# A change to a kernel

A Trainium2 kernel in raw Bass. Each change is traced through the code before it is run; then its result is given, and at the end why.

## The inputs

From the reference program:

~~~python
D_MODEL = 1024
BATCH = 1
SEQ = 256
DEPTH = 1
HEAD_DIM = 64
N_HEADS_A = 8
N_KV_A = 2
GQA_GROUP = N_HEADS_A // N_KV_A
N_HEADS_B = 8
WIDTH_A = N_HEADS_A * HEAD_DIM
WIDTH_B = N_HEADS_B * HEAD_DIM
KV_WIDTH_A = N_KV_A * HEAD_DIM
IN_WIDTH = WIDTH_A + 2 * KV_WIDTH_A + 3 * WIDTH_B
D_FF = 2816
CONV_WIDTH = 3
GRID_W = 64
ROPE_THETA = 10000.0
ROPE_AXIS_DIM = HEAD_DIM // 2
Q_BLOCK = 128
DIL_BLOCK = 64
DILATED_PATTERNS = ((128, 1), (512, 4), (2048, 16))
NORM_EPS = 1e-6
NEG_INF = -1e30
DEPTH_2 = 2
CTX_LEN = 256
ATT_HEADS = 8
ATT_HEAD_DIM = 64
ATT_QK_DIM = ATT_HEADS * 2 * ATT_HEAD_DIM
ATT_V_DIM = ATT_HEADS * 2 * ATT_HEAD_DIM
ROPE_BASE = 10000.0
ROPE_PAIRS = ATT_HEAD_DIM // 4
SSD_D_INNER = 2 * D_MODEL
SSD_HEAD_DIM = 64
SSD_HEADS = SSD_D_INNER // SSD_HEAD_DIM
SSD_GROUPS = 8
SSD_STATE = 128
SSD_CONV = 5
SSD_CHUNK = 128
SSD_CONV_DIM = SSD_D_INNER + 2 * SSD_GROUPS * SSD_STATE
D_FF_2 = 4 * D_MODEL
N_BRANCH = 2
N_MOD = 6
_drawn_inputs = setup_inputs
def setup_inputs(seed=0):
    out = dict(first_inputs(seed))
    for name, value in second_inputs(seed + 1).items():
        if name != "x":
            out[name + "_2"] = value
    return out
def setup_inputs(seed=0):
    import zlib
    import numpy as np
    out = dict(_drawn_inputs(seed))
    spreads = {}
    factors = {'conv_b': 4.52,
     'norm_mix_g_2': 4.553,
     'conv_b_2': 8.0,
     'ssd_d_2': 8.0,
     'ssd_norm_g_2': 7.683,
     'lambda_q1_2': 4.79,
     'lambda_k1_2': 8.0,
     'lambda_q2_2': 8.0,
     'lambda_k2_2': 8.0,
     'attn_subln_g_2': 8.0}
    for name, (base, spread) in spreads.items():
        noise = np.random.default_rng([zlib.crc32(name.encode()), seed]).standard_normal(out[name].shape)
        drawn = base * np.exp(spread * noise) if base else spread * noise
        out[name] = __import__('jax').numpy.asarray(drawn.astype(out[name].dtype))
    for name, factor in factors.items():
        out[name] = (out[name] * factor).astype(out[name].dtype)
    return out
~~~

## The kernel

This version passes the check below. Parts that the changes do not touch are left out, as marked.

~~~python
from contextlib import ExitStack, contextmanager
import numpy as np
import concourse.bass as bass
from concourse import mybir
F32 = mybir.dt.float32
F32R = mybir.dt.float32r
ALU = mybir.AluOpType
ACT = mybir.ActivationFunctionType
AX = mybir.AxisListType
P = 128
SEQ = 256
T = 2 * SEQ
D = 1024
KT = D // P
# ... lines 15 to 66 left out
class Counts:
    def __init__(self, eng):
        self.eng, self.n, self.i, self.per = eng, {}, None, {}
    def skip(self, sem, k=1):
# ... lines 71 to 76 left out
    def made(self, sem, k=1):
        self.skip(sem, k)
        return sem, k
    def need(self, sem, k=1):
        self.skip(sem, k)
        return sem, self.value(sem)
    def sofar(self, sem):
        return sem, self.value(sem)
# ... lines 85 to 96 left out
def two_blocks(nc, a, const, out):
    with ExitStack() as ctx:
        def sb(name, shape):
            return ctx.enter_context(nc.sbuf_tensor(name, shape, F32))
        def sem(name):
            return ctx.enter_context(nc.semaphore(name))
# ... lines 103 to 120 left out
        R = ctx.enter_context(nc.sbuf_tensor("rounded", [P, n_work], F32R))
# ... lines 122 to 146 left out
                n_rows += m
                k += m
        flat1 = "(a b) -> a b"
        flat2 = "l (a b) -> (l a) b"
        for name in ("norm1_g", "norm2_g", "conv_b", "c_ctx_2", "final_norm_g_2", "outa_norm_g", "outb_norm_g"):
            vector(name, a[name].rearrange(flat1, b=P))
        vector("conv_w", a["conv_w"].rearrange(flat2, b=P))
        for name in ("c_2", "ada_b_2", "norm_mix_g_2", "norm_mlp_g_2", "ssd_norm_g_2", "attn_subln_g_2"):
            vector(name, a[name].rearrange(flat2, b=P))
        vector("conv_w_2", a["conv_w_2"].rearrange("l t (a b) -> (l t a) b", b=P))
        vector("conv_b_2", a["conv_b_2"].rearrange(flat2, b=P))
        for name in ("qa_norm_g", "qb_norm_g", "ka_norm_g", "kb_norm_g"):
            rows[name] = n_rows
            n_rows += 1
        n_stage = -(-n_rows // P)
        vstage = view(big2, 0, n_stage, P)
        V = sb("V", [P, n_rows])
        def col(name, j=0):
            return V[:, rows[name] + j:rows[name] + j + 1]
        def dcol(name, j, i):
            return V[:, bass.ds(i + (rows[name] + j), 1)]
        lam_in = sb("lam_in", [P, LAYERS, 4, HD])
        lam_s = sb("lam_s", [P, 3 * LAYERS * 2])
        neg_lam = sb("neg_lam", [P, LAYERS])
        head_in = sb("head_in", [P, LAYERS, 5 * SSD_HEADS])
        neg_a = sb("neg_a", [P, LAYERS, 2 * SSD_HEADS])
        cact = sb("cact", [P, KT, 32])
        ctan = sb("ctan", [P, KT, 2])
        craw = sb("craw", [P, KT, 2])
        mod = sb("mod", [P, N_MOD, 2])
        mod_in = sb("mod_in", [P, N_MOD, 2])
        ctanh_b = sb("ctanh_b", [P, T])
        amix = sb("amix", [P, KT, 2])
        amlp = sb("amlp", [P, KT, 2])
        hgate = sb("hgate", [P, KT, 2])
        eps = sb("eps", [P, 1])
        stat = sb("stat", [P, 256])
        by_head = sb("by_head", [P, TT, 7 * SSD_HEADS])
        dt, dta, wst = (by_head[:, :, n * 64:(n + 1) * 64] for n in range(3))
        of_group = sb("of_group", [P, TT, 7, GH])
        edec = sb("edec", [P, TT, 192])
        rms = ctanh_b[:, :]
        rstd = by_head[:, :, :].rearrange("p t n -> p (t n)")[:, 0:T]
        xin = view(mid_o, 0, TT, D)
        const_loaded, tables_loaded, x_loaded, vec_loaded, small_loaded = map(
            sem, ("const_loaded", "tables_loaded", "x_loaded", "vec_loaded", "small_loaded"))
        slot_loaded = [sem(f"slot_loaded{s}") for s in range(SLOTS)]
        mod_ready = sem("mod_ready")
        mod_copied = sem("mod_copied")
        mod_turned = sem("mod_turned")
        mod_read = sem("mod_read")
        tile_ready = sem("tile_ready")
        act_freed = sem("act_freed")
        dve_freed = sem("dve_freed")
        turned = sem("turned")
        turned_freed = sem("turned_freed")
        fence = sem("fence")
        act_step = sem("act_step")
        dve_step = sem("dve_step")
        pool_step = sem("pool_step")
        squares, mean_sq, rms_ready, scaled, shifted = map(
            sem, ("squares", "mean_sq", "rms_ready", "scaled", "shifted"))
        vec_ready, lam_sum, lam_exp, cond_tanh, cond_ready, mods_ready = map(
            sem, ("vec_ready", "lam_sum", "lam_exp", "cond_tanh", "cond_ready", "mods_ready"))
        head_sq, head_ms, head_rms, head_normed, rot_ready, rot_done = map(
            sem, ("head_sq", "head_ms", "head_rms", "head_normed", "rot_ready", "rot_done"))
        s_ready, max_ready, p_ready, a_ready, t_ready, at_ready, o_ready, o_done = map(
            sem, ("s_ready", "max_ready", "p_ready", "a_ready", "t_ready", "at_ready", "o_ready", "o_done"))
        y_summed, tok_rms, tok_scaled = map(sem, ("y_summed", "tok_rms", "tok_scaled"))
        conv_mid, taps_done, gate_act = map(sem, ("conv_mid", "taps_done", "gate_act"))
        dt_abs, dt_exp, dt_one, dt_ln, dta_ready, dec_ready, dec_exp = map(
            sem, ("dt_abs", "dt_exp", "dt_one", "dt_ln", "dta_ready", "dec_ready", "dec_exp"))
        conv_tanh, chan_ready, z_tanh = map(sem, ("conv_tanh", "chan_ready", "z_tanh"))
        tok_turned, tok_ready, cb_ready, cb_masked, seg_in, seg_ready, e_ready, dtu_ready, m_ready = map(
            sem, ("tok_turned", "tok_ready", "cb_ready", "cb_masked", "seg_in", "seg_ready", "e_ready",
                  "dtu_ready", "m_ready"))
        xw_ready, xd_ready, st_ready, hin_ready, y_ready, y_done = map(
            sem, ("xw_ready", "xd_ready", "st_ready", "hin_ready", "y_ready", "y_done"))
        split_ready = sem("split_ready")
        round_ready = sem("round_ready")
        hi_ready = sem("hi_ready")
        lo_ready = sem("lo_ready")
        put_aside = sem("put_aside")
        taken_back = sem("taken_back")
        relu_ready, squared = map(sem, ("relu_ready", "squared"))
        gated, out_ready, stored = map(sem, ("gated", "out_ready", "stored"))
        slab_loaded, slab_freed, slab_used, first_slab = [], [], [], {}
        mods_after = [(0, 2, 4, 6), (0, 2)]
        def part_of_slab(at, n, kt, width):
            return view(R, at[n % len(at)], kt, width)
        def lo_slab(s, kt, width):
            return view(R, AT["ring"] + s * SLAB, kt, width)
        x_aside, merged_aside = (nc.dram_tensor(name, (P, KT * T), F32, kind="Internal").ap()
                                 for name in ("x_aside", "merged_aside"))
        def aside(buf, cols):
            return buf[:, 0:KT * cols].rearrange("p (k n) -> p k n", k=KT)
        block = ctx.enter_context(nc.Block())
        def tiles(w):
            return w.rearrange("(k p) n -> p k n", p=P)
        w_in, w_out, w_up, w_down = (tiles(a[n]) for n in ("w_in", "w_out", "w_up", "w_down"))
        def of_layer(name, l):
            return tiles(a[name][l])
        def slot(s, kt, width):
            return ring[:, s, 0:kt * width].rearrange("p (k n) -> p k n", k=kt)
        raw1 = view(big1, 0, 14, SEQ)
        sq1 = view(big2, 0, 14, SEQ)
        v1 = view(mid_v, 0, LT, 640)
        rot1 = view(big1, 14 * SEQ, 3, 2 * SEQ)
        o1 = view(mid_o, 0, LT, D)
        mix1 = view(mid_a, 0, KT, SEQ)
        cv1 = view(big2, 0, 2, 2, SEQ)
        qT = [view(big1, 0, KT, T), view(big1, 0, KT, SEQ)]
        kT = view(big1, KT * T, KT, T)
        v2 = view(mid_v, 0, TT, D)
        rot2 = edec[:, :, :].rearrange("p t n -> p (t n)")[:, 0:2 * SEQ].rearrange("p (a b) -> p a b", a=2)
        mod_rows = rot2
        o2 = view(mid_o, 0, TT, D)
        prob = view(big2, 0, 2, 2 * T)
        amat = view(big2, 4 * T, 2, T)
        amatT = view(big2, 6 * T, 2, T)
        atmp = view(big2, 8 * T, 2, T)
        yg = view(big2, 0, TT, SSD_IN)
        junk = view(mid_v, 0, SSD_IN)
        squares_out = lam_in[:, 0, :, :].rearrange("p a b -> p (a b)")
        merged = [view(mid_a, 0, KT, T), view(mid_a, 0, KT, SEQ)]
        gs = view(big2, KT * T, KT, T)
        def slabs_at(*names):
            return [AT[name] + n * SLAB for name in names for n in range(2)]
        mix_at = [slabs_at("big2"), slabs_at("big2") + [AT["mid_a"] + SLAB, AT["big1"] + SLAB]]
        gate_at = [slabs_at("big2"), slabs_at("big2") + [AT["big1"] + 2 * SLAB, AT["big1"] + 3 * SLAB]]
        mlp_at = [slabs_at("mid_o"), slabs_at("mid_o", "mid_a")]
        h_hi, h_lo = view(R, AT["mid_o"], KT, T), view(R, AT["big2"] + KT * T, KT, T)
        def by_layer(name, tiles_n, at=0):
            return [view(R, AT[name] + at, tiles_n, T), view(R, AT[name] + at, tiles_n, SEQ)]
        att_hi, att_lo = by_layer("big1", KT), by_layer("big1", KT, KT * T)
        y_hi = by_layer("big1", YT)
        def y_lo(l, f):
            cols = T if l == 0 else SEQ
            return view(R, (AT["mid_v"] if f < KT else AT["mid_a"]) + f % KT * cols, cols)
        hs_hi, hs_lo = view(R, AT["mid_o"], KT, T), view(R, AT["hT"], KT, T)
        def group_hi(s, q):
            return AT["ring"] + s * SLAB + SLAB // 2 if q < 2 else AT["xT"] + (q - 2) * SLAB
        back = [view(mid_o, 0, KT, T), view(mid_o, 0, KT, SEQ)]
        merged_hi, merged_lo = by_layer("hT", KT), by_layer("mid_o", KT)
        hm_hi = [view(R, AT["mid_v"], KT, T), view(R, AT["mid_v"], KT, SEQ)]
        hm_lo = view(R, AT["hT"], KT, T)
        ffn_hi, ffn_lo = view(R, AT["big1"], FFT, SEQ), view(R, AT["big2"] + 8 * SEQ, FFT, SEQ)
        up_at, up_rest_at, down_at = slabs_at("mid_o"), slabs_at("mid_a"), slabs_at("mid_a", "mid_o")
        hid_hi, hid_lo = ([view(R, AT[big], YT, T), view(R, AT[big], HIDT, SEQ)] for big in ("big1", "big2"))
        chans = [[view(mid_a, 4 * T * (n ^ l), 4, T) for n in range(2)] for l in range(LAYERS)]
        at = 9 * P
        ctanh = [K[:, at:at + T], ctanh_b[:, :]]
        sz = [view(big1, 7168, TT, GW), view(K, at + 4 * SEQ, TT, GW)]
        xtok = view(big1, 0, TT, GW)
        btok = view(big1, 1024, TT, P)
        cb_lo = view(big1, 1536, TT, P)
        cb_up = view(big1, 2048, TT, P)
        seg_f = view(big1, 2560, 2, GH, P)
        seg_b = view(big1, 3584, 2, GH, P)
        ex = view(big1, 4608, 2, GH * P)
        dt_lo = view(big1, 5632, GH, P)
        dt_up = view(big1, 6144, 2, GH * P)
        xw = view(mid_v, 0, 6, GW)
        hin = view(mid_v, 1536, 6, GW)
        ys = view(mid_v, 3072, GW)
        yi = view(mid_v, 3328, GW)
# ... lines 313 to 487 left out
        def _(pe):
# ... lines 489 to 733 left out
            for l in range(LAYERS):
# ... lines 735 to 738 left out
                q_cols = n_half * SEQ
                pe.wait_ge(*c.need(lo_ready, KT))
                in_parts = dict(rest=lambda k: h_lo[:, k, 0:q_cols], hi_at=mix_at[l])
                hi = lambda k: h_hi[:, k, 0:q_cols]
                to_features(4, hi, q_cols, act_freed, **in_parts)
# ... lines 744 to 751 left out
                to_features(4, hi, q_cols, act_freed, **in_parts)
# ... lines 753 to 804 left out
                to_features(4, lambda k: att_hi[l][:, k, :], q_cols, dve_freed, rest=lambda k: att_lo[l][:, k, :],
# ... lines 806 to 929 left out
                to_features(4, lambda k: hs_hi[:, k, 0:q_cols], q_cols, act_freed, rest=lambda k: hs_lo[:, k, 0:q_cols],
                            hi_at=gate_at[l])
                to_features(KT, lambda k: y_hi[l][:, k, :], q_cols, dve_freed, kt=YT, width=P,
# ... lines 933 to 935 left out
                to_features(4, lambda k: merged_hi[l][:, k, :], q_cols, dve_freed, rest=lambda k: merged_lo[l][:, k, :],
                            hi_at=gate_at[l])
                stage()
                norm(q_cols)
# ... lines 940 to 944 left out
                h_parts = dict(rest=lambda k: hm_lo[:, k, 0:q_cols], hi_at=mlp_at[l])
# ... lines 946 to 963 left out
        def _(act):
# ... lines 965 to 1018 left out
            act.wait_ge(*c.sofar(turned_freed))
# ... lines 1020 to 1025 left out
            act.wait_ge(*c.sofar(act_step))
# ... lines 1027 to 1079 left out
            for t in range(LT):
                for e in range(2):
                    act.activation(junk[:, 0:512], o1[:, t, e * 512:(e + 1) * 512], ACT.Square,
                                   accum_out=stat[:, 128 + 2 * t + e:129 + 2 * t + e]).then_inc(*c.made(act_step))
                    act.wait_ge(*c.sofar(act_step))
# ... lines 1085 to 1132 left out
            for l in range(LAYERS):
                halves = 2 if l == 0 else 1
                q_cols = halves * SEQ
# ... lines 1136 to 1143 left out
                for k in range(KT):
# ... lines 1145 to 1148 left out
                    act.wait_ge(*c.sofar(shifted))
                    act.activation(h_hi[:, k, :], hT[:, k, :], ACT.Copy).then_inc(*c.made(hi_ready))
                if l == 0:
                    unloads(KT, lambda j: qT[l][:, bass.ds(j, 1), :], T, scale=HD ** -0.5)
                    unloads(KT, lambda j: kT[:, bass.ds(j, 1), :], T)
                    with c.loop(4, [(tile_ready, 4), (act_freed, 4)]) as i:
                        for t in range(TT):
                            unload(v2[:, t:t + 1, bass.ds(i * 256, 256)], 256)
                    unloads(KT, lambda j: merged[l][:, bass.ds(j, 1), :], T, ACT.Tanh, 0.5)
                else:
                    round_slab(slabs, 2, mix_at[l])
                    for j in range(KT):
                        unload(qT[l][:, j:j + 1, :], SEQ, scale=HD ** -0.5)
                        if j % 2:
                            round_slab(slabs, 3 + j // 2, mix_at[l])
                    for j in range(KT):
                        unload(kT[:, j:j + 1, :], T)
                        if j % 2:
                            round_slab(slabs, 7 + j // 2, mix_at[l])
                    for n in range(4):
                        for t in range(TT):
                            unload(v2[:, t:t + 1, n * 256:(n + 1) * 256], 256)
                        round_slab(slabs, 11 + n, mix_at[l])
                    round_slab(slabs, 15, mix_at[l])
                    for j in range(KT):
                        unload(merged[l][:, j:j + 1, :], SEQ, ACT.Tanh, 0.5)
                act.dma_start(aside(x_aside, q_cols), xT[:, :, 0:q_cols]).then_inc(*c.made(put_aside, 16))
                units = units2(l)
                def exp2(u):
                    h, q = units[u]
                    nk = T if q < LT else SEQ
                    act.wait_ge(*c.need(max_ready))
                    if u >= 2:
                        act.wait_ge(*c.need(a_ready))
                    for e in range(2):
                        act.activation(prob[:, u % 2, e * T:e * T + nk], PS[:, 2 * (u % 3) + e, 0:nk], ACT.Exp,
                                       bias=stat[:, 2 * u + e:2 * u + e + 1],
                                       accum_out=stat[:, 64 + 2 * u + e:65 + 2 * u + e]).then_inc(*c.made(p_ready))
                def sum_squares(u):
                    h, t = units[u]
                    act.wait_ge(*c.need(o_done))
                    act.wait_ge(*c.sofar(act_step))
                    act.activation(rms[:, 0:P], o2[:, t, h * P:(h + 1) * P], ACT.Square,
                                   accum_out=stat[:, 192 + t * HEADS + h:193 + t * HEADS + h]).then_inc(*c.made(act_step))
                n_u = len(units)
                for u in range(n_u + 4):
                    if u < n_u:
                        exp2(u)
                    if 1 <= u <= n_u:
                        weightsT(u - 1, T if units[u - 1][1] < LT else SEQ)
                    if u >= 4:
                        sum_squares(u - 4)
                act.wait_ge(*c.sofar(act_step))
                c.skip(a_ready, 2)
                c.skip(o_ready, 2)
                act.activation(stat[:, 224:224 + ny * HEADS], stat[:, 192:192 + ny * HEADS], ACT.Sqrt, scale=1.0 / P,
                               bias=eps[:, 0:1]).then_inc(*c.made(tok_rms))
                if l:
                    for n in range(16, 20):
                        round_slab(slabs, n, mix_at[l])
                c.skip(tok_scaled, ny)
                passed(TT)
                c.skip(dve_freed, TT)
                for f in range(KT):
                    turned_to(att_hi[l][:, f, :], q_cols, col("attn_subln_g_2", l), hi_ready)
                s0 = first_slab["ssd", l]
                def round_of_group(g, q):
                    s, words = (s0 + q) % SLOTS, SLAB // 2 if q < 2 else SLAB
                    loaded, at = slab_loaded[s0 + q]
                    act.wait_ge(loaded, g * (32 if q == 2 else 16) + at)
                    act.activation(view(R, group_hi(s, q), words), ring[:, s, 0:words], ACT.Copy).then_inc(*c.made(round_ready))
                act.wait_ge(*c.need(dt_abs))
                act.activation(dtx[1][:, :, :], dtx[0][:, :, :], ACT.Abs).then_inc(*c.made(act_step))
                act.wait_ge(*c.sofar(act_step))
                act.activation(dtx[2][:, :, :], dtx[1][:, :, :], ACT.Exp, scale=-1.0).then_inc(*c.made(dt_exp))
                for k in range(KT // 2):
                    act.activation(hs_hi[:, k, :], hT[:, k, :], ACT.Copy).then_inc(*c.made(hi_ready))
                act.wait_ge(*c.need(dt_one))
                act.activation(dtx[4][:, :, :], dtx[3][:, :, :], ACT.Ln).then_inc(*c.made(dt_ln))
                for k in range(KT // 2, KT):
                    act.activation(hs_hi[:, k, :], hT[:, k, :], ACT.Copy).then_inc(*c.made(hi_ready))
                for t in range(TT):
                    act.wait_ge(*c.need(dec_ready))
                    act.activation(edec[:, t, :], PS[:, 4 + t, 0:192], ACT.Exp)\
                        .then_inc(*c.made(dec_exp))
                    if t == 0:
# ... lines 1235 to 1241 stand in the diff
                act.dma_start(aside(merged_aside, q_cols)[:, KT // 2:, :], merged[l][:, KT // 2:, :]).then_inc(*c.made(put_aside, 16))
                passed(KT)
                stage()
                nz = ny // 2
                cw = rows["conv_w_2"] + l * 160
                cb = rows["conv_b_2"] + l * 32
                c.skip(chan_ready, -2)
                def conv(g, p, j):
                    act.wait_ge(*c.need(tile_ready))
                    st, off = (2, j) if j < 2 else (1, 16 + 8 * (j - 2))
                    act.activation(chans[l][p][:, j, :], PS[:, j % 3, :], ACT.Identity, scale=V[:, bass.ds(g * st + (cw + 64 + off), 1)],
                                   bias=V[:, bass.ds(g * st + (cb + off), 1)]).then_inc(*c.made(conv_mid))
                    act.wait_ge(*c.need(dve_freed))
                    _, used = c.need(chan_ready)
                    if c.i is not None or used > 0:
                        act.wait_ge(chan_ready, used)
                    act.activation(ctanh[j % 2], chans[l][p][:, j, :], ACT.Tanh).then_inc(*c.made(conv_tanh))
                def gate_of_z(p, b):
                    act.wait_ge(*c.need(tile_ready))
                    act.activation(sz[p][:, 2 * b:2 * b + 2, :], PS[:, (4 + b) % 3, :].rearrange("p (t n) -> p t n", t=2), ACT.Tanh,
                                   scale=0.5).then_inc(*c.made(z_tanh))
                def to_tok(first):
                    if not first:
                        act.wait_ge(*c.need(xd_ready, ny))
                    for n in range(2):
                        act.wait_ge(*c.need(tok_turned))
                        act.activation(xtok[:, 2 * n:2 * n + 2, :], PS[:, 3 + n, :].rearrange("p (t n) -> p t n", t=2), ACT.Copy)\
                            .then_inc(*c.made(tok_ready))
                    act.wait_ge(*c.need(tok_turned))
                    act.activation(btok[:, :, :], PS[:, 5, :].rearrange("p (t n) -> p t n", t=TT), ACT.Copy)\
                        .then_inc(*c.made(tok_ready))
                def decays(t):
                    act.wait_ge(*c.need(seg_ready))
                    if t >= 2:
                        act.wait_ge(*c.need(y_ready))
                    act.activation(ex[:, t % 2, :], PS[:, 7 - t % 2, :], ACT.Exp).then_inc(*c.made(e_ready))
                def squares_of(g):
                    for t in range(ny):
                        act.wait_ge(*c.need(y_done))
                        act.wait_ge(*c.sofar(act_step))
                        act.activation(squares_out, yg[:, t, bass.ds(g * GW, GW)], ACT.Square,
                                       accum_out=stat[:, bass.ds(g + (128 + t * GROUPS), 1)]).then_inc(*c.made(act_step))
                def turn_of(g, p, last=None, products=True, first=False):
                    if products:
                        round_of_group(g, 0)
                        round_of_group(g, 1)
                    for b in range(nz):
                        gate_of_z(p, b)
                    c.skip(dve_freed, nz)
                    to_tok(first)
                    if products:
                        round_of_group(g, 2)
                        conv(g, 1 - p, 0)
                    decays(0)
                    decays(1)
                    if not first:
                        squares_of(last)
                    for j in range(1, 4):
                        if products:
                            conv(g, 1 - p, j)
                            if j == 1:
                                round_of_group(g, 3)
# ... lines 1304 to 1309 stand in the diff
                turn_of(1, 0, first=True)
                counted = [(y_done, ny), (act_step, ny), (round_ready, 4), (tile_ready, 4 + nz), (conv_mid, 4),
                           (dve_freed, 4 + nz), (chan_ready, 4), (conv_tanh, 4),
                           (z_tanh, nz), (tok_turned, 3), (tok_ready, 3),
                           (seg_ready, ny), (y_ready, ny), (xd_ready, ny), (e_ready, ny)]
                with c.loop(GROUPS // 2 - 1, [(q, 2 * k) for q, k in counted]) as i:
                    turn_of(i * 2 + 2, 1, i * 2)
                    turn_of(i * 2 + 3, 0, i * 2 + 1)
                turn_of(None, 1, GROUPS - 2, products=False)
                squares_of(GROUPS - 1)
                c.skip(chan_ready, 2)
                c.skip(xd_ready, ny)
                tile[0] += (4 + nz) * GROUPS
                stage()
                act.dma_start(xT[:, :, 0:q_cols], aside(x_aside, q_cols)).then_inc(*c.made(taken_back, 16))
                act.wait_ge(*c.need(y_summed))
                act.activation(stat[:, 160:160 + ny], stat[:, 168:168 + ny], ACT.Sqrt, scale=1.0 / SSD_IN, bias=eps[:, 0:1])\
                    .then_inc(*c.made(tok_rms))
                c.skip(tok_scaled, ny)
                for f in range(YT):
                    turned_to(y_hi[l][:, f, :], q_cols, col("ssd_norm_g_2", l * YT + f), hi_ready)
                stage()
                s0 = first_slab["gs", l]
                slabs = range(s0, s0 + 16)
                if l == 0:
                    unloads(KT, lambda j: gs[:, bass.ds(j, 1), :], T, ACT.Tanh, 0.5)
                else:
                    for n in range(3):
                        round_slab(slabs, n, gate_at[l])
                    for j in range(KT):
                        unload(gs[:, j:j + 1, 0:SEQ], SEQ, ACT.Tanh, 0.5)
                        if j % 2:
                            round_slab(slabs, 3 + j // 2, gate_at[l])
                act.dma_start(back[l], aside(merged_aside, q_cols)).then_inc(*c.made(taken_back, 16))
                passed(KT)
                for k in range(KT):
                    if l:
                        round_slab(slabs, 7 + k, gate_at[l])
                    act.wait_ge(*c.need(gated))
                    act.activation(merged_hi[l][:, k, :], back[l][:, k, :], ACT.Copy).then_inc(*c.made(hi_ready))
                if l:
                    round_slab(slabs, 15, gate_at[l])
                passed(KT)
                c.skip(dve_freed, 2 * KT)
                stage()
                norm(q_cols)
                s0 = first_slab["mlp", l]
                slabs = range(s0, s0 + HIDT)
                if l:
                    for n in range(2):
                        round_slab(slabs, n, mlp_at[l])
                for k in range(KT):
                    for e in range(halves):
                        r = slice(e * SEQ, (e + 1) * SEQ)
                        act.wait_ge(*c.need(scaled))
                        act.activation(hm_hi[l][:, k, r], hT[:, k, r], ACT.Identity, bias=mod[:, 24 + k, e:e + 1])\
                            .then_inc(*c.made(hi_ready))
                c.skip(lo_ready, 3 * KT + halves * KT)
                def square(n):
                    b = tile[0] % 4
                    tile[0] += 1
                    act.wait_ge(*c.need(relu_ready))
                    act.activation(PS[:, b, 0:q_cols], PS[:, b, 0:q_cols], ACT.Square).then_inc(*c.made(squared))
                    act.wait_ge(*c.sofar(squared))
                    act.activation(hid_hi[l][:, n:n + 1, :], PS[:, b:b + 1, 0:q_cols], ACT.Copy).then_inc(*c.made(hi_ready))
                if l == 0:
                    for half in range(2):
                        for n in range(YT):
                            square(n)
                        c.skip(tile_ready, YT)
                        c.skip(lo_ready, YT)
                        passed(KT)
                        c.skip(dve_freed, KT)
                else:
                    round_slab(slabs, 2, mlp_at[l])
                    for n in range(HIDT):
                        square(n)
                        if n % 2:
                            round_slab(slabs, 3 + n // 2, mlp_at[l])
                    for n in range(3 + HIDT // 2, HIDT):
                        round_slab(slabs, n, mlp_at[l])
                    c.skip(tile_ready, HIDT)
                    c.skip(lo_ready, HIDT)
# ... lines 1393 to 1407 left out
        def _(dve):
# ... lines 1409 to 1414 left out
            def settle(sem=None):
                dve.wait_ge(*c.sofar(sem or dve_step))
# ... lines 1417 to 1621 left out
            for l in range(LAYERS):
                halves = 2 if l == 0 else 1
                q_cols = halves * SEQ
# ... lines 1625 to 1700 left out
                for f in range(KT):
                    rest_of_turned(att_lo[l][:, f, :], att_hi[l][:, f, :], col("attn_subln_g_2", l), q_cols)
# ... lines 1703 to 1720 left out
                def merge(n):
                    b = next_tile()
                    h = merged[l][:, n:n + 1, :]
                    dve.scalar_tensor_tensor(out=h, in0=h, scalar=1.0, in1=PS[:, b:b + 1, 0:q_cols], op0=ALU.add,
# ... lines 1725 to 1861 left out
                for f in range(YT):
                    rest_of_turned(y_lo(l, f), y_hi[l][:, f, :], col("ssd_norm_g_2", l * YT + f), q_cols)
# ... lines 1864 to 1868 left out
                for k in range(KT):
                    b = next_tile()
                    g = gs[:, k, 0:q_cols]
                    m = back[l][:, k, :]
                    dve.scalar_tensor_tensor(out=g, in0=g, scalar=1.0, in1=PS[:, b, 0:q_cols], op0=ALU.add, op1=ALU.mult)\
# ... lines 1874 to 1893 left out
                norm(lambda k, e: amlp[:, k, e:e + 1], q_cols)
# ... lines 1895 to 1904 left out
                def relu_of():
                    b = next_tile()
                    h = PS[:, b, 0:q_cols]
                    dve.tensor_scalar(h, h, 0.0, None, ALU.max).then_inc(*c.made(relu_ready))
                    return b
                def rest_of_hidden(n, b):
                    dve.wait_ge(*c.need(hi_ready))
                    dve.tensor_tensor(hid_lo[l][:, n, :], PS[:, b, 0:q_cols], hid_hi[l][:, n, :], ALU.subtract)\
# ... lines 1913 to 1935 left out
        def _(pool):
# ... lines 1937 to 1969 left out
            def split(slabs, hi_at):
                def one(q, i, slope, free_slope):
# ... lines 1972 to 1981 left out
                    pool.wait_ge(*c.sofar(pool_step))
# ... lines 1983 to 2000 left out
            for l in range(LAYERS):
# ... lines 2002 to 2021 left out
                def group(g, first=False, products=True):
# ... lines 2023 to 2028 left out
                    pool.wait_ge(*c.sofar(pool_step))
# ... lines 2030 to 2069 left out
                    pool.wait_ge(*c.sofar(xd_ready))
# ... lines 2071 to 2123 left out
~~~

## The check

Each version is built for the chip and then run in the instruction-level simulator with its race detector on. The run must end, and the outputs must be finite and agree with the reference within bounds. A version can fail by a data race, a semaphore race, a deadlock, NaN or inf, wrong values, a read of memory that it has not written, or a refusal by the build. The simulator fills memory that was never written with NaN and refuses most reads of bytes that still belong to an earlier tile.

## Change 1, to the kernel above

~~~diff
--- before.py
+++ after.py
@@ -1235,7 +1235,7 @@
                         act.wait_ge(*c.need(dve_freed, KT // 2))
                         act.dma_start(aside(merged_aside, q_cols)[:, 0:KT // 2, :], merged[l][:, 0:KT // 2, :])\
                             .then_inc(*c.made(put_aside, 16))
-                        act.wait_ge(*c.sofar(put_aside))
+                        first_half = c.sofar(put_aside)
                 for q in range(4):
                     round_of_group(0, q)
                 act.wait_ge(*c.need(dve_freed, KT // 2))
@@ -1304,6 +1304,7 @@
                         if 2 <= j < ny:
                             decays(j)
                     c.skip(y_ready, 2)
+                act.wait_ge(*first_half)
                 for j in range(4):
                     conv(0, 0, j)
                 act.wait_ge(*c.sofar(put_aside))
~~~

### Trace

1. The diff.
Hunk 1, inside the ACT branch `if t == 0:`: `act.wait_ge(*c.sofar(put_aside))` becomes `first_half = c.sofar(put_aside)`. The pair (semaphore, value) is kept in a Python name and no instruction is emitted.
Hunk 2: `act.wait_ge(*first_half)` is added before `for j in range(4): conv(0, 0, j)`. It touches the semaphore `put_aside`, and indirectly the buffers of the DMAs counted on it: xT, `merged`, `x_aside`, `merged_aside`.

2. The name. `first_half` is bound at t = 0 of `for t in range(TT)`, in each pass of `for l in range(LAYERS)`, and is used later in that same pass. `sofar` returns `sem, self.value(sem)` without advancing, so the saved value is the count at that point. The name raises no build problem.

3. Values for l = 0. The ACT increments printed for `put_aside`, in order:
`act.dma_start(aside(x_aside, q_cols), xT[:, :, 0:q_cols])` takes the count to 16.
The DMA of `merged[l][:, 0:KT // 2, :]` takes it to 32, and `first_half` is (put_aside, 32).
The DMA of `merged[l][:, KT // 2:, :]` takes it to 48.
The last `act.wait_ge(*c.sofar(put_aside))`, after the convs, asks for 48. Before the change the wait for 32 stood before the third DMA was issued, so only the first two DMAs could meet it, and both had to finish.

4. Does conv still follow the first half's read? `chans[0][0]` is `view(mid_a, 0, 4, T)`, words 0 to 2047, and `merged[0][:, 0:4, :]` is the same words. conv(0, 0, 0) writes there, so the wait for 32 protects a real overlap. For l = 1, `chans[1][0]` starts at word 4*T = 2048 while `merged[1]` ends at 8*256 = 2048, so `conv(0, 0, j)` overlaps nothing of `merged` in that layer.

5. Can other increments now meet the wait for 32 in layer 0? At the new place all three DMAs have been issued. No ACT wait on `put_aside` lies between them in the printed lines: `need(dve_freed, KT // 2)` orders DVE work, not DMA completion. x_aside (16) plus the third DMA (16) give 32 while the first half still reads. The Trainium skill's DMA page says completion is not FIFO per issuing engine, and warns that two DMAs in flight sharing one semaphore can pass a wait early on the later one's increments. So this wait can be met by different increments: a semaphore race, with conv(0, 0, 0) overwriting `merged` behind it.

6. What else did the removed wait cover? Its value 32 also demanded the x_aside DMA, which reads xT. Just after its old place comes `for q in range(4): round_of_group(0, q)`. Its target is `group_hi(s, q)`: for q = 0 and 1 it is the ring, but for q = 2 and 3 it is `AT["xT"] + (q - 2) * SLAB`. So round_of_group(0, 2) writes the first words of xT. Its only wait is `act.wait_ge(loaded, g * (32 if q == 2 else 16) + at)`, on a `slab_loaded` semaphore, which concerns the ring's load.

7. Does anything printed order the x_aside read before that write? From the x_aside DMA to this point, ACT waits on `max_ready`, `a_ready`, `o_done`, `act_step`, `dt_abs`, `dt_one`, `dec_ready` and `dve_freed`, besides waits inside helpers not printed. None of the printed ones is a DMA completion. `passed(KT)` and `stage()` come later. The DVE and SP lines in between are partly left out; nothing printed there waits on `put_aside`. Issue order on ACT does not help: the DMA runs on its own engines, and here its completion is known only from the full count on `put_aside`. Elapsed attention time is not an order either. So ACT's write into xT is unordered with the DMA's read of xT, in both layers.

8. The rest. The third DMA reads `merged[:, 4:]`, and the final wait for 48 still precedes `passed(KT)` and the group turns that write the other half of chans. That final wait counts all increments and stands. No new operand, space or bank appears, and no cycle: every DMA waited for has already been issued.

9. Weighing. Two faults stand: the xT write in round_of_group(0, 2) with no completed x_aside before it, and the ambiguous wait for 32. The first is met earlier in ACT's stream, before the new wait is reached, and it is unordered on every schedule that the printed lines show. The forecast is a data race on xT, with the semaphore race a close second should an unseen wait cover x_aside.

Verdict before the run: it fails with a data race (chance of passing: 4 in 100).

### Result

The version failed with a data race.

~~~text
RaceCondition: Single-core race (core 0)
WRITE(rounded) without proper synchronization with prior op READ(xT) that updates put_aside to 16, but this WRITE only waited on put_aside >= 0. The prior op is SDMA packets on HWDGE queue of Activation (qActDynamicHW) engines 0,1,2,3,4,5,6,7,8,9,10,11,12,13,14,15 (#29 on engine 0).
Prior Instruction I-11407 : ACT DMACopy out=[dt.float32@x_aside_set:[[4096, 128], [1, 4096]]] in=[dt.float32@xT_set:[[4096, 128], [1, 4096]]] queue=qActDynamicHW mode=Copy oob_is_err=True cce_op=AluOpType.bypass single_packet=False ant_dge_precooked=True  update:S[put_aside]+=16
Current Instruction I-11771 : ACT Activation wait:S[slot_loaded3]>=416 out=[dt.float32r@rounded_set:[[45056, 128], [1, 2048]]] in=[dt.float32@ring_set+6144:[[8192, 128], [1, 2048]], 0, 1, 0] func=ActivationFunctionType.Copy  update:S[round_ready]++1
~~~

## Trying a fix

Steps 6 and 7 found it: I-11771 is `round_of_group(0, 2)`, I-11407 the `x_aside` DMA. The repair needs a wait for 16 before the next DMA is issued; step 5's shared count needs the wait for 32 before the third.

~~~diff
--- before.py
+++ after.py
@@ -1234,4 +1234,5 @@
                     if t == 0:
                         act.wait_ge(*c.need(dve_freed, KT // 2))
+                        act.wait_ge(*c.sofar(put_aside))
                         act.dma_start(aside(merged_aside, q_cols)[:, 0:KT // 2, :], merged[l][:, 0:KT // 2, :])\
                             .then_inc(*c.made(put_aside, 16))
@@ -1240,4 +1241,5 @@
                     round_of_group(0, q)
                 act.wait_ge(*c.need(dve_freed, KT // 2))
+                act.wait_ge(*first_half)
                 act.dma_start(aside(merged_aside, q_cols)[:, KT // 2:, :], merged[l][:, KT // 2:, :]).then_inc(*c.made(put_aside, 16))
                 passed(KT)
@@ -1305,5 +1307,4 @@
                             decays(j)
                     c.skip(y_ready, 2)
-                act.wait_ge(*first_half)
                 for j in range(4):
                     conv(0, 0, j)
~~~

In layer 0 the wait for 16 sees only the `x_aside` DMA, and the wait for 32 comes before the third DMA exists, so neither count is ambiguous. The first half's wait still stands later than in the original, past the remaining `edec` work and `round_of_group`. No count changes and no cycle appears. The remaining risk is left-out work on another engine that relied, through `dec_exp` or `round_ready`, on the early completion of the first half. That seems unlikely. Chance of passing: 90 in 100.

The patched version passed the check.

The run confirms both waits together; neither was run alone, and the patched version was not run on a chip. The patch cures the fault. Because the three DMAs still share `put_aside`, it gives up the overlap of the `x_aside` DMA with the first half's, which the kernel above allowed. It also gives up the overlap of the two halves with each other, which only change 1 allowed. The try says that the repair "needs" these two waits, which is too strong: the one wait for 32 at its old place also orders all of this, and so would separate semaphores for the DMAs, each waited for before its buffer is written. The first half's wait moves later only as far as the third DMA, not to the convs.

## Why change 1 failed

The deciding rule comes from the Trainium skill's DMA page: only the full completion count shows that a DMA is done, and issue order does not. Before the change, the one wait for both DMAs stood ahead of every `round_of_group` call, and so protected xT as well as `merged`. Whether the store would still be reading xT after the attention work is not run.

The trace in hindsight. The forecast was right. Steps 6 and 7 decided it, by asking what else the removed wait covered and finding the xT target.

Step 8 is false where it says "the final wait for 48 still precedes `passed(KT)`": that wait stands after the four `conv(0, 0, j)` calls, and `passed(KT)` comes directly after the second half's DMA is issued. The wait does precede `turn_of(1, 0, first=True)`.

Step 7 rested in part on left-out DVE and helper lines; the message's `put_aside >= 0` settles that doubt for layer 0. The failing version did not get as far as layer 1.

Step 7 leaves `slab_loaded` out of its list of ACT's waits, although the printed `round_of_group` waits on it and it is a DMA completion. It counts the loads of the ring and not the read of xT, so the conclusion stands.

Step 5 is right that the wait for 32 is ambiguous, but its sum is false. All three DMAs are issued on ACT's queue, and within one ring a later packet's write comes after an earlier packet's read. All 16 increments of the third DMA therefore cannot arrive while the first half still reads. A mix can: some engines may have posted for all three DMAs while others have posted only for `x_aside`, and the sum reaches 32 with the first half unfinished on those others.

The ambiguous wait for 32 in step 5 was never run as a failure. The patched version does not have it: each of its waits on `put_aside` comes before the next DMA counted there is issued.

To carry over. When a wait on a cumulative DMA semaphore is moved later, list every earlier DMA its value covers and check each instruction between the old and new place against those DMAs' buffers, aliased views included. Include the work of other engines that was ordered after the old wait only through the waiting engine's increments. Check too whether DMAs issued before the new place can supply the same count.
